# A change to a kernel

A Trainium2 kernel in Tile. Each change is traced through the code before it is run; then its result is given, and at the end why.

## The inputs

From the reference program:

~~~python
D_MODEL = 1024
BATCH = 1
SEQ = 256
DEPTH = 2
N_MIXERS = 2
N_A_LAYERS = (DEPTH + 1) // 2
N_B_LAYERS = DEPTH // 2
EPS = 1e-6
D_FF = ((8 * D_MODEL // 3 + 127) // 128) * 128
A_DK = 128
A_DV = 128
A_HEADS = D_MODEL // A_DK
A_CONV = 4
A_CHUNK = 64
B_HD = 64
B_HEADS = D_MODEL // B_HD
B_KV_HEADS = 4
B_WINDOW = 128
B_BLOCK = 128
DEPTH_2 = 1
HEAD_DIM = 64
ATTN_Q_HEADS = D_MODEL // (2 * HEAD_DIM)
ATTN_KV_HEADS = ATTN_Q_HEADS // 4
ATTN_GROUP = ATTN_Q_HEADS // ATTN_KV_HEADS
ATTN_WIDTH = ATTN_Q_HEADS * HEAD_DIM
KV_WIDTH = ATTN_KV_HEADS * HEAD_DIM
WINDOW = 128
BLOCK = 128
ROPE_THETA = 500000.0
ROT_DIM = HEAD_DIM // 4
RWKV_HEADS = D_MODEL // (2 * HEAD_DIM)
RWKV_WIDTH = RWKV_HEADS * HEAD_DIM
DECAY_RANK = 64
ICLR_RANK = 64
GATE_RANK = 128
N_BRANCH = 2
D_FF_2 = 4 * D_MODEL
PLE_DIM = 256
NORM_EPS = 1e-6
GN_EPS = 64e-5
O_Q = 0
O_K = O_Q + ATTN_WIDTH
O_V = O_K + KV_WIDTH
O_RWKV = O_V + KV_WIDTH
O_GATE = O_RWKV + RWKV_COLS
_drawn_inputs = setup_inputs
def setup_inputs(seed=0):
    out = dict(first_inputs(seed))
    for name, value in second_inputs(seed + 1).items():
        if name != "x":
            out[name + "_2"] = value
    return out
def setup_inputs(seed=0):
    import zlib
    import numpy as np
    out = dict(_drawn_inputs(seed))
    spreads = {}
    factors = {'ffn1_norm': 3.741,
     'ffn2_norm': 4.946,
     'a_out_norm': 4.998,
     'b_sinks': 8.577,
     'q_norm_2': 8.0,
     'k_norm_2': 8.0,
     'sink_2': 8.0,
     'w2_2': 4.435,
     'k_k_2': 4.038,
     'k_a_2': 3.266,
     'lnx_w_2': 3.857,
     'lnx_b_2': 8.0,
     'norm_ple_2': 26.328,
     'b_b_in': 6.519,
     'b_b_out': 6.877}
    for name, (base, spread) in spreads.items():
        noise = np.random.default_rng([zlib.crc32(name.encode()), seed]).standard_normal(out[name].shape)
        drawn = base * np.exp(spread * noise) if base else spread * noise
        out[name] = __import__('jax').numpy.asarray(drawn.astype(out[name].dtype))
    for name, factor in factors.items():
        out[name] = (out[name] * factor).astype(out[name].dtype)
    return out
~~~

## The kernel

This version passes the check below. Parts that the changes do not touch are left out, as marked.

~~~python
from contextlib import ExitStack
import numpy as np
import concourse.bass as bass
import concourse.tile as tile
from concourse import mybir
F32 = mybir.dt.float32
F32R = mybir.dt.float32r
AF = mybir.ActivationFunctionType
ALU = mybir.AluOpType
PSUM = bass.MemoryType.PSUM
P = 128
D = 1024
KT = D // P
NFF = 22
EPS = 1e-6
NEG = -1e30
VEC_COLS = {}
def _vec_layout():
    at = 0
    for name, n in (
        ("ffn1_0", 8), ("ffn1_1", 8), ("mix_0", 8), ("mix_1", 8), ("ffn2_0", 8), ("ffn2_1", 8),
        ("norm_mix", 8), ("norm_ffn", 8), ("norm_ple", 8), ("conv", 96), ("b_qk", 10),
        ("mu", 14), ("a0", 8), ("k_k", 4), ("k_a", 4), ("r_k", 8), ("final", 8),
    ):
        VEC_COLS[name] = (at, n)
        at += n
    return at
VEC_N = _vec_layout()
ROW_COLS = {}
def _row_layout():
    at = 0
    for name, n in (
        ("final", 1024), ("b_out", 1024), ("b_v", 256), ("out_norm", 128), ("dt", 8), ("A_log", 8),
        ("sinks_b", 16), ("sink_2", 8), ("w0", 1024),
        ("lnx_w", 512), ("lnx_b", 512), ("qk_norm", 640),
    ):
        ROW_COLS[name] = (at, n)
        at += n
    return at
ROW_N = _row_layout()
# ... lines 41 to 78 left out
        at = 0
# ... lines 80 to 84 left out
CONSTS, CONST_COLS = _consts()
def program(tc, a, out, stages=None):
    with ExitStack() as ctx:
        _program(ctx, tc, a, out, stages)
def _program(ctx, tc, a, out, stages):
    nc = tc.nc
    def on(name):
        return stages is None or name in stages
    cpool = ctx.enter_context(tc.tile_pool(name="const", bufs=1))
    wpool = ctx.enter_context(tc.tile_pool(name="weights", bufs=1))
    hpool = ctx.enter_context(tc.tile_pool(name="acts", bufs=1))
    psA = ctx.enter_context(tc.tile_pool(name="psA", bufs=4, space=PSUM))
    psB = ctx.enter_context(tc.tile_pool(name="psB", bufs=4, space=PSUM))
    def bank(pool=None):
        pool = pool or psB
        return pool.tile([P, 512], F32, tag="A" if pool is psA else "B", name="bank")
    x = [[cpool.tile([P, 512], F32, tag=f"x{h}{n}", name=f"x{h}{n}") for n in range(2)] for h in range(2)]
# ... lines 102 to 105 left out
    def consts(pool, group):
        v = a["c_" + group]
        cst[group] = pool.tile(list(v.shape), F32, tag="c_" + group, name="c_" + group)
        nc.sync.dma_start(cst[group], v)
    consts(cpool, "base")
    vec = cpool.tile([P, VEC_N], F32, tag="vec", name="vec")
    nc.sync.dma_start(vec, a["vec"])
    def C(name):
        g, o, n = CONST_COLS[name]
        return cst[g][:, o:o + n]
    def V(name):
        o, n = VEC_COLS[name]
        return vec[:, o:o + n]
    def load_row(pool, name, tag=None):
        o, n = ROW_COLS[name]
        t = pool.tile([P, n], F32, tag=tag or "row_" + name, name="row_" + name)
        nc.sync.dma_start(t, a["rows"][0, o:o + n].partition_broadcast(P))
        return t
    ident, ones = C("ident"), C("ones")
    mhalf = cpool.tile([P, 16], F32, tag="mhalf", name="mhalf")
    nc.vector.memset(mhalf, -0.5)
    def weights(ap):
        n = ap.shape[-1]
        raw = wpool.tile([P, n], F32, tag="raw", bufs=4, name="raw")
        nc.sync.dma_start(raw, ap)
        hi = wpool.tile([P, n], F32R, tag="wh", bufs=5, name="wh")
        lo = wpool.tile([P, n], F32R, tag="wl", bufs=5, name="wl")
        nc.scalar.copy(hi, raw)
        nc.vector.tensor_tensor(lo, raw, hi.bitcast(F32), ALU.subtract)
        return hi, lo
    def mm3(o, l, r, start, stop, **kw):
        nc.tensor.matmul(o, l[0], r[0], start=start, stop=False, **kw)
        nc.tensor.matmul(o, l[0], r[1], start=False, stop=False, **kw)
        nc.tensor.matmul(o, l[1], r[0], start=False, stop=stop, **kw)
    def mm(o, lhsT, rhs, start=True, stop=True, **kw):
        nc.tensor.matmul(o, lhsT, rhs, start=start, stop=stop, **kw)
    def rsqrt(o, in_, n):
        nc.gpsimd.tensor_tensor(o, in_, mhalf[:, :n], ALU.pow)
    def split_act(src, n, tag="aT", bufs=3):
        hi = hpool.tile([P, n], F32R, tag=tag + "h", bufs=bufs, name="ah")
        lo = hpool.tile([P, n], F32R, tag=tag + "l", bufs=bufs, name="al")
        nc.scalar.copy(hi, src)
        nc.vector.tensor_tensor(lo, src, hi.bitcast(F32), ALU.subtract)
        return hi, lo
    def norm_T(wn):
        hT = []
        for kp in range(KT // 2):
            ps = bank()
            for q in range(2):
                k = 2 * kp + q
                for h in range(2):
                    c = k % 4
                    nc.tensor.transpose(ps[:, q * 256 + h * P:q * 256 + (h + 1) * P],
                                        x[h][k // 4][:, c * P:(c + 1) * P], ident)
            for q in range(2):
                k = 2 * kp + q
                hi = hpool.tile([P, 256], F32R, tag="hTh", bufs=8, name="hTh")
                lo = hpool.tile([P, 256], F32R, tag="hTl", bufs=8, name="hTl")
                src = ps[:, q * 256:(q + 1) * 256]
                nc.scalar.activation(hi, src, AF.Copy, scale=wn[:, k:k + 1])
                nc.vector.scalar_tensor_tensor(lo, src, wn[:, k:k + 1], hi.bitcast(F32), ALU.mult, ALU.subtract)
                hT.append((hi, lo))
        return hT
    def norm_stats():
        st = hpool.tile([P, 8], F32, tag="nstat", bufs=2, name="nstat")
        for n in range(2):
            for h in range(2):
                junk = hpool.tile([P, 512], F32, tag="junk", bufs=1, name="junk")
                nc.scalar.activation(junk, x[h][n], AF.Square, accum_out=st[:, n * 2 + h:n * 2 + h + 1])
        nc.vector.tensor_tensor(st[:, 4:6], st[:, 0:2], st[:, 2:4], ALU.add)
        nc.vector.tensor_scalar(st[:, 4:6], st[:, 4:6], 1.0 / D, EPS, ALU.mult, ALU.add)
        rstd = hpool.tile([P, 2], F32, tag="rstd", bufs=2, name="rstd")
        rsqrt(rstd, st[:, 4:6], 2)
        return rstd
    def across(rstd):
        ps = bank()
        for h in range(2):
            dg = hpool.tile([P, P], F32, tag="dg", bufs=2, name="dg")
            nc.vector.tensor_scalar(dg, ident, rstd[:, h:h + 1], None, ALU.mult)
            mm(ps[:, h * P:(h + 1) * P], ones, dg)
        rb = hpool.tile([P, 256], F32, tag="rb", bufs=2, name="rb")
        nc.scalar.copy(rb, ps[:, :256])
        return rb
    def norm(wn):
        hT = norm_T(wn)
        rstd = norm_stats()
        return hT, rstd, across(rstd)
    def token_major(hT, blocks, n, pool=None):
        accs = [bank(pool) for _ in range(2)]
        per = 1024 // n
        for i, ap in enumerate(blocks):
            w = weights(ap)
            for q in range(per):
                k = per * i + q
                for h in range(2):
                    mm3(accs[h][:, :n], [t[:, h * P:(h + 1) * P] for t in hT[k]],
                        [t[:, q * n:(q + 1) * n] for t in w], k == 0, k == len(hT) - 1)
        return accs
    def channel_major(hT, ap, pool=None):
        w = weights(ap)
        ps = bank(pool)[:, :256]
        for k in range(KT):
            mm3(ps, [t[:, k * P:(k + 1) * P] for t in w], hT[k], k == 0, k == KT - 1)
        return ps
    class Residual:
        def __init__(self, total, scale=None, hold=3):
            self.acc = [[bank(psA) for _ in range(2)] for _ in range(2)]
            self.total, self.scale, self.hold = total, scale, hold
            self.i, self.held = 0, []
        def _mms(self, i, aT, w, n):
            for h in range(2):
                mm3(self.acc[h][n], [t[:, h * P:(h + 1) * P] for t in aT],
                    [t[:, n * 512:(n + 1) * 512] for t in w], i == 0, i == self.total - 1)
        def add(self, aT, w):
            i = self.i
            self.i += 1
            if i < self.total - self.hold:
                for n in range(2):
                    self._mms(i, aT, w, n)
                return
            self.held.append((i, aT, w))
            if self.i == self.total:
                for n in range(2):
                    for e in self.held:
                        self._mms(*e, n)
                    for h in range(2):
                        if self.scale is None:
                            nc.vector.tensor_tensor(x[h][n], self.acc[h][n], x[h][n], ALU.add)
                        else:
                            sc = self.scale if isinstance(self.scale, float) else self.scale[:, h:h + 1]
                            nc.vector.scalar_tensor_tensor(x[h][n], self.acc[h][n], sc, x[h][n], ALU.mult, ALU.add)
    def ffn(w, wn):
        hT, rstd, rb = norm(wn)
        half = hpool.tile([P, 2], F32, tag="half", bufs=2, name="half")
        nc.vector.tensor_scalar(half, rstd, 0.5, None, ALU.mult)
        res = Residual(NFF, half)
        pend = None
        for j in range(NFF):
            g, u, d = (weights(w[j, :, i * 1024:(i + 1) * 1024]) for i in range(3))
            ps = bank()
            for k in range(KT):
                for i, t in enumerate((g, u)):
                    mm3(ps[:, i * 256:(i + 1) * 256], [z[:, k * P:(k + 1) * P] for z in t], hT[k],
                        k == 0 and i == 0, k == KT - 1, skip_group_check=True)
            gs = hpool.tile([P, 256], F32, tag="gs", bufs=2, name="gs")
            nc.vector.tensor_tensor(gs, ps[:, 0:256], rb, ALU.mult)
            nc.scalar.activation(gs, gs, AF.Silu)
            av = hpool.tile([P, 256], F32, tag="av", bufs=2, name="av")
            nc.vector.tensor_tensor(av, ps[:, 256:512], gs, ALU.mult)
            if pend:
                res.add(*pend)
            pend = (split_act(av, 256), d)
        res.add(*pend)
    def tri_inverse(pool, L, nu, masks, sign, transposed):
        def bc(m):
            return m.unsqueeze(1).to_broadcast([P, nu, P])
        def t4(tag, bufs=2):
            return pool.tile([P, nu, P], F32, tag=tag, bufs=bufs, name=tag)
        def flat(ps):
            return ps[:, :nu * P].rearrange("p (u s) -> p u s", u=nu)
        op = ALU.subtract if sign > 0 else ALU.add
        X, Y = t4("X", 2 if transposed else 4), t4("Y", 3 if transposed else 2)
        Lm = t4("Lm")
        nc.vector.tensor_tensor(Lm, L, bc(masks[0]), ALU.mult)
        nc.vector.tensor_tensor(X, bc(ident), Lm, op)
        ps = bank()
        for u in range(nu):
            nc.tensor.transpose(ps[:, u * P:(u + 1) * P], Lm[:, u], ident)
        nc.vector.tensor_tensor(Y, bc(ident), flat(ps), op)
        for l in range(1, len(masks)):
            last = l == len(masks) - 1
            Lm = t4("Lm")
            nc.vector.tensor_tensor(Lm, L, bc(masks[l]), ALU.mult)
# ... lines 279 to 281 left out
            T = t4("T")
            nc.scalar.copy(T, flat(ps))
            psx = psy = None
            if transposed or not last:
                psy = bank()
                for u in range(nu):
                    mm(psy[:, u * P:(u + 1) * P], X[:, u], T[:, u])
            if not transposed or not last:
                psx = bank()
                for u in range(nu):
                    mm(psx[:, u * P:(u + 1) * P], T[:, u], X[:, u])
            for M, ps in ((X, psx), (Y, psy)):
                if ps is not None:
                    nc.vector.tensor_tensor(M, M, flat(ps), op)
        return Y if transposed else X
    def deltanet():
        H = 8
        SC = P ** -0.5
        hT, rstd, rb = norm(V("mix_0"))
        with tc.tile_pool(name="delta", bufs=1) as dp:
            def tl(shape, tag, bufs=1, dt=F32):
                return dp.tile([P] + list(shape), dt, tag=tag, bufs=bufs, name=tag)
            def col(tag):
                return tl([2, H], "c_" + tag)
            def flat(t):
                return t.rearrange("p c h -> p (c h)")
            consts(dp, "delta")
            onw, dt, alog = (load_row(dp, n) for n in ("out_norm", "dt", "A_log"))
            wba = tl([KT * 16], "wba")
            nc.sync.dma_start(wba, a["a_w_ba"])
            wbah, wbal = tl([KT * 16], "wbah", dt=F32R), tl([KT * 16], "wbal", dt=F32R)
            nc.scalar.copy(wbah, wba)
            nc.vector.tensor_tensor(wbal, wba, wbah.bitcast(F32), ALU.subtract)
            hrstd = tl([2], "hrstd")
            nc.vector.tensor_scalar(hrstd, rstd, 0.5, None, ALU.mult)
            ps = bank()
            for k in range(KT):
                mm3(ps[:16, :256], [t[:, k * 16:(k + 1) * 16] for t in (wbah, wbal)], hT[k], k == 0, k == KT - 1)
            baT = dp.tile([16, 256], F32, tag="baT", name="baT")
            nc.scalar.copy(baT, ps[:16, :256])
            ps = bank()
            for c in range(2):
                nc.tensor.transpose(ps[:, c * 16:(c + 1) * 16], baT[:, c * P:(c + 1) * P], ident[:16, :16])
            ba = tl([2, 16], "ba")
            for c in range(2):
                nc.vector.tensor_scalar(ba[:, c], ps[:, c * 16:(c + 1) * 16], rstd[:, c:c + 1], None, ALU.mult)
            beta, e, g, z = (col(n) for n in ("beta", "e", "g", "z"))
            nc.scalar.activation(beta, ba[:, :, 0:8], AF.Tanh, scale=0.5)
            nc.vector.tensor_scalar(beta, beta, 0.5, 0.5, ALU.mult, ALU.add)
            nc.vector.tensor_tensor(z, ba[:, :, 8:16], dt.unsqueeze(1).to_broadcast([P, 2, H]), ALU.add)
            nc.vector.scalar_tensor_tensor(e, z, -1.0, z, ALU.mult, ALU.min)
            nc.scalar.activation(e, e, AF.Exp)
            nc.scalar.activation(alog, alog, AF.Exp)
            nc.scalar.activation(e, e, AF.Ln, bias=ones[:, 0:1])
            nc.vector.scalar_tensor_tensor(z, z, 0.0, e, ALU.max, ALU.add)
            nc.vector.scalar_tensor_tensor(g, z, -1.0, alog.unsqueeze(1).to_broadcast([P, 2, H]), ALU.mult, ALU.mult)
            ps = bank()
            mm(ps[:, 0:16], C("tri"), flat(g))
# ... lines 340 to 343 left out
            nc.vector.tensor_tensor(flat(kd), ps[:, 16:32], flat(G), ALU.subtract)
            nc.scalar.activation(kd, kd, AF.Exp)
            nc.scalar.activation(eG, G, AF.Exp)
            conv = V("conv").rearrange("p (t j) -> p t j", j=4)
            v3 = lambda y: y.rearrange("p (c t) -> p c t", c=2)
            vu = lambda y: y.rearrange("p (u t) -> p u t", t=P)
            pairs = []
            def decays(pr):
                gt = tl([2, 2, P], "gt")
                nc.vector.tensor_tensor(gt, C("tri").unsqueeze(1).unsqueeze(1).to_broadcast([P, 2, 2, P]),
                                        g[:, :, 2 * pr:2 * pr + 2].unsqueeze(3).to_broadcast([P, 2, 2, P]), ALU.mult)
                ps = bank()
                mm(ps, ones, gt.rearrange("p c h t -> p (c h t)"))
                GA, GL = tl([4, P], "GA", 2), tl([4, P], "GL", 2)
                for dst, m, bias, scale in ((GA, "maskA", nG, 1.0), (GL, "maskL", G, -1.0)):
                    gm = tl([4, P], "gm", 2)
                    nc.vector.tensor_tensor(gm, vu(ps), C(m).unsqueeze(1).to_broadcast([P, 4, P]), ALU.add)
                    for u in range(4):
                        h = 2 * pr + u % 2
                        nc.scalar.activation(dst[:, u], gm[:, u], AF.Exp, bias=bias[:, u // 2, h:h + 1], scale=scale)
                return GA, GL
            def project(h, i, dst):
                ps = channel_major(hT, a["a_w_qkv"][h, i], psA)
                xp = tl([260], "xp", 2)
                nc.vector.memset(xp[:, 0:3], 0.0)
                nc.vector.tensor_tensor(xp[:, 3:259], ps, rb, ALU.mult)
                acc = tl([256], "cacc", 2)
                cw = conv[:, i * 8 + h]
                nc.scalar.activation(acc, xp[:, 0:256], AF.Copy, scale=cw[:, 0:1])
                for j in range(1, 4):
                    nc.vector.scalar_tensor_tensor(acc, xp[:, j:j + 256], cw[:, j:j + 1], acc, ALU.mult, ALU.add)
                th = tl([256], "th", 2)
                nc.scalar.activation(th, acc, AF.Tanh, scale=0.5)
                nc.vector.scalar_tensor_tensor(dst, v3(th), 1.0, v3(acc), ALU.add, ALU.mult)
            for pr in range(4):
                GA, GL = decays(pr)
                KQ = tl([2, 2, 2, P], "KQ", 2)
# ... lines 381 to 383 left out
                for hh in range(2):
# ... lines 385 to 414 left out
                    for c in range(2):
                        nc.vector.scalar_tensor_tensor(L4[:, 2 * c + hh], pk4[:, c, 0], b2[:, c, hh:hh + 1],
                                                       GL[:, 2 * c + hh], ALU.mult, ALU.mult)
                    hv = lambda t: t.rearrange("p (c e) s -> p c e s", c=2)[:, :, hh]
                    nc.vector.tensor_tensor(hv(AT), pk4[:, :, 1], hv(GA), ALU.mult)
                Y = tri_inverse(dp, L4, 4, [C(f"lev{l}") for l in range(7)], 1, True)
                U = tl([4, P], "U", 2)
                O = tl([4, P], "O", 4)
                cs4 = tl([2, 2], "cs4", 4)
                pairs.append((O, cs4))
                ps = bank()
                for hh in range(2):
# ... lines 427 to 440 left out
                for hh in range(2):
                    nc.scalar.activation(qs[:, hh], ps1[:, 256 + hh * P:256 + (hh + 1) * P], AF.Copy,
                                         scale=eG[:, 1, 2 * pr + hh:2 * pr + hh + 1])
                ps2 = bank()
                for hh in range(2):
                    mm(ps2[:, hh * P:(hh + 1) * P], Y[:, 2 + hh], R[:, 2 + hh])
                nc.scalar.copy(U[:, 2:4], vu(ps2[:, 0:256]))
                po = bank()
                for u in range(4):
                    mm(po[:, u * P:(u + 1) * P], AT[:, u], U[:, u])
                nc.scalar.copy(O[:, 0:2], vu(po[:, 0:256]))
                nc.vector.tensor_tensor(O[:, 2:4], vu(po[:, 256:512]), qs, ALU.add)
                ssq, m4 = tl([2, 2], "ssq", 2), tl([2, 2], "m4", 2)
                for u in range(4):
                    junk = tl([P], "junk2")
                    nc.scalar.activation(junk, O[:, u], AF.Square, accum_out=ssq[:, u // 2, u % 2:u % 2 + 1])
                rqp = rq[:, :, 2 * pr:2 * pr + 2]
                nc.vector.tensor_tensor(m4, rqp, rqp, ALU.mult)
                nc.vector.tensor_tensor(m4, m4, ssq, ALU.mult)
                nc.vector.tensor_scalar(m4, m4, 1.0 / P, EPS, ALU.mult, ALU.add)
                rsqrt(flat(m4), flat(m4), 4)
                nc.vector.scalar_tensor_tensor(cs4, m4, 0.5, rqp, ALU.mult, ALU.mult)
            res = Residual(KT)
            for n in range(2):
                accs = token_major(hT, [a["a_w_z"][n, i] for i in range(4)], 512)
                zs = [tl([4, P], t, 2) for t in ("GA", "GL")]
                for h in range(2):
                    tz, zr = tl([4, P], "gm", 2), tl([4, P], "gm", 2)
                    nc.scalar.activation(tz, vu(accs[h]), AF.Tanh, scale=hrstd[:, h:h + 1])
                    nc.vector.scalar_tensor_tensor(zr, vu(accs[h]), rstd[:, h:h + 1],
                                                   onw.unsqueeze(1).to_broadcast([P, 4, P]), ALU.mult, ALU.mult)
                    nc.vector.scalar_tensor_tensor(zs[h], tz, 1.0, zr, ALU.add, ALU.mult)
                for i in range(4):
                    h = 4 * n + i
                    O, cs4 = pairs[h // 2]
                    ps = bank()
                    for c in range(2):
                        ont = tl([P], "ont", 2)
                        nc.vector.scalar_tensor_tensor(ont, O[:, 2 * c + h % 2], cs4[:, c, h % 2:h % 2 + 1],
                                                       zs[c][:, i], ALU.mult, ALU.mult)
                        nc.tensor.transpose(ps[:, c * P:(c + 1) * P], ont, ident)
                    res.add(split_act(ps[:, :256], 256), weights(a["a_w_out"][h]))
    def sliding_window():
        hT, rstd, rb = norm(V("mix_1"))
        with tc.tile_pool(name="swa", bufs=1) as sp:
            def tl(shape, tag, bufs=1, dt=F32):
                return sp.tile([P] + list(shape), dt, tag=tag, bufs=bufs, name=tag)
            consts(sp, "swa")
            bv, bo, sk = (load_row(sp, n) for n in ("b_v", "b_out", "sinks_b"))
            for n in range(2):
                for h in range(2):
                    nc.gpsimd.tensor_tensor(x[h][n], x[h][n], bo[:, n * 512:(n + 1) * 512], ALU.add)
            nsk = tl([16], "nsk")
            nc.vector.tensor_scalar(nsk, sk, -1.0, None, ALU.mult)
            bqk = V("b_qk")
            def project(t, dst):
                ps = channel_major(hT, a["b_w_qk"][t], psA)
                tmp = tl([256], "ptmp", 2)
                nc.vector.tensor_tensor(tmp, ps, rb, ALU.mult)
                nc.scalar.activation(dst, tmp, AF.Identity, bias=bqk[:, t:t + 1])
            kT = [tl([256], f"kT{i}") for i in range(2)]
            for i in range(2):
                project(8 + i, kT[i])
            acc = token_major(hT, [a["b_w_v"][i] for i in range(2)], 256, psA)
            v = tl([2, 256], "v")
            for c in range(2):
                nc.vector.scalar_tensor_tensor(v[:, c], acc[c][:, :256], rstd[:, c:c + 1], bv, ALU.mult, ALU.add)
            res = None
            outs = []
            for i in range(2):
                po = [None, None]
                den = tl([2, 8], "den", 2)
                nm = tl([8, 2], "nm", 2)
                pend = []
                for g in range(4):
                    qT = tl([256], "qT", 2)
                    project(i * 4 + g, qT)
                    for e in range(2):
                        kv, j = 2 * i + e, e * 4 + g
                        hd = kv * 4 + g
                        r = slice(e * 64, e * 64 + 64)
                        ps = bank()
                        mm(ps[:, 0:128], qT[r, 0:P], kT[i][r, 0:P])
                        mm(ps[:, 128:384], qT[r, P:256], kT[i][r, :])
                        sm = tl([384], "sm", 2)
                        mx = tl([2], "mx", 2)
                        band = C("band")
                        nc.vector.tensor_tensor_reduce(out=sm[:, 0:128], in0=ps[:, 0:128], in1=band[:, 128:256], scale=1.0,
                                                       scalar=-3e38, op0=ALU.add, op1=ALU.max, accum_out=mx[:, 0:1])
                        nc.vector.tensor_tensor_reduce(out=sm[:, 128:384], in0=ps[:, 128:384], in1=band, scale=1.0,
                                                       scalar=-3e38, op0=ALU.add, op1=ALU.max, accum_out=mx[:, 1:2])
                        nc.vector.tensor_scalar(nm[:, j], mx, -0.125, nsk[:, hd:hd + 1], ALU.mult, ALU.min)
                        pr = tl([384], "pr", 3)
                        for b, (lo, hi) in enumerate(((0, 128), (128, 384))):
                            nc.scalar.activation(pr[:, lo:hi], sm[:, lo:hi], AF.Exp, scale=0.125, bias=nm[:, j, b:b + 1],
                                                 accum_out=den[:, b, j:j + 1])
                        pt = bank()
                        for w in range(3):
                            nc.tensor.transpose(pt[:, w * P:(w + 1) * P], pr[:, w * P:(w + 1) * P], ident)
                        prT = tl([384], "prT", 3)
                        nc.vector.tensor_copy(prT, pt[:, :384])
                        if po[0] is None:
                            po = [bank(psA) for _ in range(2)]
                        vs = slice(kv * 64, kv * 64 + 64)
                        os_ = slice(j * 64, j * 64 + 64)
                        mm(po[0][:, os_], prT[:, 0:P], v[:, 0, vs])
                        mm(po[1][:, os_], prT[:, P:256], v[:, 0, vs], True, False)
                        mm(po[1][:, os_], prT[:, 256:384], v[:, 1, vs], False, True)
                es = tl([2, 8], "es", 2)
                for b in range(2):
                    nc.vector.tensor_tensor(es[:, b], sk[:, i * 8:i * 8 + 8], nm[:, :, b], ALU.add)
                nc.scalar.activation(es, es, AF.Exp)
                nc.vector.tensor_tensor(den, den, es, ALU.add)
                nc.vector.reciprocal(den, den)
                for b in range(2):
                    o = tl([8, 64], "o", 4)
                    nc.vector.tensor_tensor(o, po[b].rearrange("p (j d) -> p j d", j=8),
                                            den[:, b].unsqueeze(2).to_broadcast([P, 8, 64]), ALU.mult)
                    outs.append(o.rearrange("p j d -> p (j d)"))
            res = Residual(KT)
            for k in range(KT):
                i, c = k // 4, k % 4
                ps = bank()
                for b in range(2):
                    nc.tensor.transpose(ps[:, b * P:(b + 1) * P], outs[2 * i + b][:, c * P:(c + 1) * P], ident)
                res.add(split_act(ps[:, :256], 256), weights(a["b_w_out"][k]))
    def sub_pool(name):
        pool = tc.tile_pool(name=name, bufs=1)
        class Sub:
            def __enter__(self):
                self.pool = pool.__enter__()
                return self
            def __exit__(self, *e):
                return pool.__exit__(*e)
            def __call__(self, shape, tag, bufs=1, dt=F32):
                return self.pool.tile([P] + list(shape), dt, tag=tag, bufs=bufs, name=tag)
        return Sub()
    c4 = lambda y: y.rearrange("p (c t) -> p c t", c=4)
    h8 = lambda y: y.rearrange("p (h s) -> p h s", h=8)
    b8 = lambda y: y.unsqueeze(2).to_broadcast([P, 8, 64])
    outer, inner = slice(0, 4, 3), slice(1, 3)
    CHUNK_COL = {("o", 0): 0, ("i", 0): 1, ("i", 1): 2, ("o", 1): 3}
    def second_mixer():
        wc = hpool.tile([P, 8], F32, tag="wc", bufs=1, name="wc")
        nc.vector.tensor_tensor(wc, V("final"), V("norm_mix"), ALU.mult)
        hT = norm_T(wc)
        r1 = norm_stats()
        with sub_pool("fin") as fp:
            fin = load_row(fp.pool, "final")
            for n in range(2):
                for h in range(2):
                    nc.vector.scalar_tensor_tensor(x[h][n], x[h][n], r1[:, h:h + 1], fin[:, n * 512:(n + 1) * 512],
                                                   ALU.mult, ALU.mult)
        if stages is not None and stages[-1] == "fn":
            return
        r2 = norm_stats()
        rstd = hpool.tile([P, 2], F32, tag="rstd2", bufs=1, name="rstd2")
        nc.vector.tensor_tensor(rstd, r1, r2, ALU.mult)
        rb = across(rstd)
        with sub_pool("attn_out") as keep:
            attn = gqa(keep, hT, rstd)
            with sub_pool("rwkv") as keep2:
                rw = rwkv(keep2, hT, rb)
                merge(hT, rstd, attn, rw)
    def shifted(pt, hT, rb, t, dst):
        ps = channel_major(hT, a["w_rwkv"][t], psA)
        zp = pt([258], "zp", 2)
        nc.vector.memset(zp[:, 0:258:257], 0.0)
        nc.vector.tensor_tensor(zp[:, 1:257], ps, rb, ALU.mult)
        zm = pt([256], "zm")
        nc.scalar.activation(zm, zp[:, 1:257], AF.Copy, scale=omm[:, t:t + 1])
        zn = pt([256], "zn", 2)
        nc.vector.tensor_tensor(zn, zp[:, 0:256], zp[:, 2:258], ALU.add)
        nc.vector.scalar_tensor_tensor(dst, zn, hmu[:, t:t + 1], zm, ALU.mult, ALU.add)
    def rwkv(keep, hT, rb):
        BK = [[keep([2, 4, 64], f"BK{t}{d}") for d in range(2)] for t in range(4)]
        AR = [[keep([2, 4, 64], f"AR{t}{d}") for d in range(2)] for t in range(4)]
# ... lines 618 to 624 left out
        py = [bank(psA) for _ in range(2)]
# ... lines 626 to 632 left out
    omm = cpool.tile([P, 14], F32, tag="omm", name="omm")
    hmu = cpool.tile([P, 14], F32, tag="hmu", name="hmu")
    nc.vector.tensor_scalar(omm, V("mu"), -1.0, 1.0, ALU.mult, ALU.add)
    nc.vector.tensor_scalar(hmu, V("mu"), 0.5, None, ALU.mult)
    def rwkv_prep(pt, hT, rb, BK, AR, sf, vtok, bon, gl):
# ... lines 638 to 644 left out
        EH = float(np.exp(-0.5) / 2)
# ... lines 646 to 728 left out
        nc.scalar.activation(gl, gl, AF.Tanh, scale=0.5)
        nc.vector.tensor_scalar(gl, gl, 0.5, 0.5, ALU.mult, ALU.add)
    def rwkv_scan(st, BK, AR, sf, vtok, py):
# ... lines 732 to 738 left out
        S = st([4, 2, P], "S")
        nc.gpsimd.memset(S, 0.0)
        for i in range(4):
# ... lines 742 to 745 left out
            def both(M, t, d):
                c = cs[d]
                return M[t][d][:, c // 2, 2 * (c % 2):2 * (c % 2) + 2].rearrange("p w s -> p (w s)")
            def part(M, t, d, which):
                c = cs[d]
                return M[t][d][:, c // 2, CHUNK_COL[(which, c % 2)]]
            M = [st([8, P], "M", 3) for _ in range(2)]
            Z = Zs[par]
# ... lines 754 to 763 left out
            UV = [st([512], "UV", 3) for _ in range(2)]
# ... lines 765 to 773 left out
            X = [tri_inverse(st.pool, Z[g], 4, [C(f"lev{par}{l}") for l in range(6)], -1, False) for g in range(2)]
# ... lines 775 to 787 left out
            R = st([512], "R")
# ... lines 789 to 813 left out
    def rwkv_post(pt, py, vtok, bon, gl, rw):
# ... lines 815 to 817 left out
        for m in range(2):
# ... lines 819 to 835 left out
            nc.vector.tensor_tensor(yc, yc, pg, ALU.mult)
    def merge(hT, rstd, attn, rw):
        with sub_pool("merge") as pt:
            hrstd = pt([2], "hrstd")
# ... lines 840 to 866 left out
            for k in range(KT):
# ... lines 868 to 870 left out
                res.add(split_act(ps[:, :256], 256), weights(a["w_out"][k]))
    def gqa(keep, hT, rstd):
        outs = [keep([512], f"ao{m}") for m in range(2)]
        with sub_pool("gqa") as tl:
            gqa_body(tl, hT, rstd, outs)
        return outs
    def gqa_body(tl, hT, rstd, outs):
        consts(tl.pool, "gqa")
        qkn, sk = load_row(tl.pool, "qk_norm"), load_row(tl.pool, "sink_2")
        nsk = tl([8], "nsk")
# ... lines 881 to 884 left out
        vs = []
# ... lines 886 to 947 left out
    def ffn_relu2():
        hT = norm_T(V("norm_ffn"))
        rstd = norm_stats()
        sq = hpool.tile([P, 2], F32, tag="half", bufs=2, name="half")
        nc.vector.tensor_tensor(sq, rstd, rstd, ALU.mult)
        res = Residual(32, sq)
        pend = None
        for j in range(32):
            ps = channel_major(hT, a["w_ff1"][j])
            d = weights(a["w_ff2"][j])
            r = hpool.tile([P, 256], F32, tag="gs", bufs=2, name="gs")
            nc.scalar.activation(r, ps, AF.Relu)
            av = hpool.tile([P, 256], F32, tag="av", bufs=2, name="av")
# ... lines 961 to 965 left out
    def ple():
        with tc.tile_pool(name="ple", bufs=1) as sp:
            pT = sp.tile([P, 512], F32, tag="pT", name="pT")
# ... lines 969 to 972 left out
            for n in range(2):
                pw = []
                acc = token_major(ps_, [a["w_ple"][n]], 512, psA)
                for h in range(2):
                    t = sp.tile([P, 512], F32, tag="pw", bufs=4, name="pw")
# ... lines 978 to 980 left out
                for h in range(2):
                    g = sp.tile([P, 512], F32, tag="pg", bufs=2, name="pg")
# ... lines 983 to 1008 left out
def pack(inputs):
    A = {k: np.asarray(v) for k, v in inputs.items()}
    o = {"x": A["x"][0], **CONSTS}
    def tiles(w, n):
        K, N = w.shape
        return w.reshape(K // P, P, N // n, n).transpose(2, 0, 1, 3)
    def pieces(w, n, per):
        t = tiles(w, n)
        B, KK = t.shape[:2]
        return t.reshape(B, KK // per, per, P, n).transpose(0, 1, 3, 2, 4).reshape(B, KK // per, P, per * n)
    def glu(gu, down):
        g = np.stack([pieces(w, P, KT)[:, 0] for w in (gu[:, :NFF * P], gu[:, NFF * P:])], axis=2)
        return np.concatenate([g.reshape(NFF, P, 2 * D), down.reshape(NFF, P, D)], axis=2)
# ... lines 1022 to 1034 left out
    B = {k[:-2]: v for k, v in A.items() if k.endswith("_2")}
    w = B["w_in"][0]
    q2 = np.concatenate([np.arange(64) + 64 * hd for t in range(4) for hd in (t, 4 + t)])
# ... lines 1038 to 1053 left out
    def put(name, v):
        at, n = VEC_COLS[name]
        vec[:, at:at + n] = v
    def cols(v):
        return v.reshape(-1, P).T
# ... lines 1059 to 1069 left out
    def putr(name, v):
        at, n = ROW_COLS[name]
        row[0, at:at + n] = v.reshape(-1)
# ... lines 1073 to 1083 left out
    putr("qk_norm", np.concatenate([np.tile(B["q_norm"][0], 8), np.tile(B["k_norm"][0], 2)]))
    o["vec"], o["rows"] = vec, row
    return {k: np.ascontiguousarray(v) for k, v in o.items()}
def kernel(**inputs):
# ... lines 1088 to 1091 left out
    for name, v in pack(inputs).items():
        arrays[f"in_{name}_dram"] = v
        aps[name] = nc.dram_tensor(f"in_{name}_dram", v.shape, mybir.dt.from_np(v.dtype), kind="ExternalInput").ap()
    out = nc.dram_tensor("out_0_dram", (256, D), F32, kind="ExternalOutput").ap()
# ... lines 1096 to 1100 left out
~~~

## The check

Each version is built for the chip and then run in the instruction-level simulator with its race detector on. The run must end, and the outputs must be finite and agree with the reference within bounds. A version can fail by a data race, a semaphore race, a deadlock, NaN or inf, wrong values, a read of memory that it has not written, or a refusal by the build. The simulator fills memory that was never written with NaN and refuses most reads of bytes that still belong to an earlier tile. Tile gives a tile its slot at its first write; tiles of one tag take their slots in the order in which the code first writes them, while other ready work may be reordered; a deadlock over slots is found when the kernel is built.

## Change 1, to the kernel above

~~~diff
--- before.py
+++ after.py
@@ -188,10 +188,9 @@
         return rb
     def norm(wn):
         hT = norm_T(wn)
-        rstd = norm_stats()
-        return hT, rstd, across(rstd)
+        return hT, norm_stats()
     def token_major(hT, blocks, n, pool=None):
-        accs = [bank(pool) for _ in range(2)]
+        accs = [bank(pool or psA) for _ in range(2)]
         per = 1024 // n
         for i, ap in enumerate(blocks):
             w = weights(ap)
@@ -209,7 +208,7 @@
         return ps
     class Residual:
         def __init__(self, total, scale=None, hold=3):
-            self.acc = [[bank(psA) for _ in range(2)] for _ in range(2)]
+            self.acc = None
             self.total, self.scale, self.hold = total, scale, hold
             self.i, self.held = 0, []
         def _mms(self, i, aT, w, n):
@@ -219,6 +218,8 @@
         def add(self, aT, w):
             i = self.i
             self.i += 1
+            if self.acc is None:
+                self.acc = [[bank(psA) for _ in range(2)] for _ in range(2)]
             if i < self.total - self.hold:
                 for n in range(2):
                     self._mms(i, aT, w, n)
@@ -235,7 +236,8 @@
                             sc = self.scale if isinstance(self.scale, float) else self.scale[:, h:h + 1]
                             nc.vector.scalar_tensor_tensor(x[h][n], self.acc[h][n], sc, x[h][n], ALU.mult, ALU.add)
     def ffn(w, wn):
-        hT, rstd, rb = norm(wn)
+        hT, rstd = norm(wn)
+        rb = None
         half = hpool.tile([P, 2], F32, tag="half", bufs=2, name="half")
         nc.vector.tensor_scalar(half, rstd, 0.5, None, ALU.mult)
         res = Residual(NFF, half)
@@ -247,6 +249,8 @@
                 for i, t in enumerate((g, u)):
                     mm3(ps[:, i * 256:(i + 1) * 256], [z[:, k * P:(k + 1) * P] for z in t], hT[k],
                         k == 0 and i == 0, k == KT - 1, skip_group_check=True)
+            if rb is None:
+                rb = across(rstd)
             gs = hpool.tile([P, 256], F32, tag="gs", bufs=2, name="gs")
             nc.vector.tensor_tensor(gs, ps[:, 0:256], rb, ALU.mult)
             nc.scalar.activation(gs, gs, AF.Silu)
@@ -297,7 +301,7 @@
     def deltanet():
         H = 8
         SC = P ** -0.5
-        hT, rstd, rb = norm(V("mix_0"))
+        hT, rstd = norm(V("mix_0"))
         with tc.tile_pool(name="delta", bufs=1) as dp:
             def tl(shape, tag, bufs=1, dt=F32):
                 return dp.tile([P] + list(shape), dt, tag=tag, bufs=bufs, name=tag)
@@ -317,6 +321,7 @@
             ps = bank()
             for k in range(KT):
                 mm3(ps[:16, :256], [t[:, k * 16:(k + 1) * 16] for t in (wbah, wbal)], hT[k], k == 0, k == KT - 1)
+            rb = across(rstd)
             baT = dp.tile([16, 256], F32, tag="baT", name="baT")
             nc.scalar.copy(baT, ps[:16, :256])
             ps = bank()
@@ -460,28 +465,27 @@
                 nc.vector.tensor_scalar(m4, m4, 1.0 / P, EPS, ALU.mult, ALU.add)
                 rsqrt(flat(m4), flat(m4), 4)
                 nc.vector.scalar_tensor_tensor(cs4, m4, 0.5, rqp, ALU.mult, ALU.mult)
-            res = Residual(KT)
+            zs = [[tl([4, P], t, 2) for t in ("GA", "GL")] for _ in range(2)]
             for n in range(2):
                 accs = token_major(hT, [a["a_w_z"][n, i] for i in range(4)], 512)
-                zs = [tl([4, P], t, 2) for t in ("GA", "GL")]
                 for h in range(2):
                     tz, zr = tl([4, P], "gm", 2), tl([4, P], "gm", 2)
                     nc.scalar.activation(tz, vu(accs[h]), AF.Tanh, scale=hrstd[:, h:h + 1])
                     nc.vector.scalar_tensor_tensor(zr, vu(accs[h]), rstd[:, h:h + 1],
                                                    onw.unsqueeze(1).to_broadcast([P, 4, P]), ALU.mult, ALU.mult)
-                    nc.vector.scalar_tensor_tensor(zs[h], tz, 1.0, zr, ALU.add, ALU.mult)
-                for i in range(4):
-                    h = 4 * n + i
-                    O, cs4 = pairs[h // 2]
-                    ps = bank()
-                    for c in range(2):
-                        ont = tl([P], "ont", 2)
-                        nc.vector.scalar_tensor_tensor(ont, O[:, 2 * c + h % 2], cs4[:, c, h % 2:h % 2 + 1],
-                                                       zs[c][:, i], ALU.mult, ALU.mult)
-                        nc.tensor.transpose(ps[:, c * P:(c + 1) * P], ont, ident)
-                    res.add(split_act(ps[:, :256], 256), weights(a["a_w_out"][h]))
+                    nc.vector.scalar_tensor_tensor(zs[n][h], tz, 1.0, zr, ALU.add, ALU.mult)
+            res = Residual(KT)
+            for h in range(H):
+                O, cs4 = pairs[h // 2]
+                ps = bank()
+                for c in range(2):
+                    ont = tl([P], "ont", 2)
+                    nc.vector.scalar_tensor_tensor(ont, O[:, 2 * c + h % 2], cs4[:, c, h % 2:h % 2 + 1],
+                                                   zs[h // 4][c][:, h % 4], ALU.mult, ALU.mult)
+                    nc.tensor.transpose(ps[:, c * P:(c + 1) * P], ont, ident)
+                res.add(split_act(ps[:, :256], 256), weights(a["a_w_out"][h]))
     def sliding_window():
-        hT, rstd, rb = norm(V("mix_1"))
+        hT, rstd = norm(V("mix_1"))
         with tc.tile_pool(name="swa", bufs=1) as sp:
             def tl(shape, tag, bufs=1, dt=F32):
                 return sp.tile([P] + list(shape), dt, tag=tag, bufs=bufs, name=tag)
@@ -493,70 +497,87 @@
             nsk = tl([16], "nsk")
             nc.vector.tensor_scalar(nsk, sk, -1.0, None, ALU.mult)
             bqk = V("b_qk")
+            rb = None
             def project(t, dst):
+                nonlocal rb
                 ps = channel_major(hT, a["b_w_qk"][t], psA)
+                if rb is None:
+                    rb = across(rstd)
                 tmp = tl([256], "ptmp", 2)
                 nc.vector.tensor_tensor(tmp, ps, rb, ALU.mult)
                 nc.scalar.activation(dst, tmp, AF.Identity, bias=bqk[:, t:t + 1])
             kT = [tl([256], f"kT{i}") for i in range(2)]
-            for i in range(2):
-                project(8 + i, kT[i])
-            acc = token_major(hT, [a["b_w_v"][i] for i in range(2)], 256, psA)
             v = tl([2, 256], "v")
+            band = C("band")
+            den, nm = tl([2, 16], "den"), tl([16, 2], "nm")
+            po = {}
+            outs = []
+            def scores(i, g, e, qT):
+                j = i * 8 + e * 4 + g
+                r = slice(e * 64, e * 64 + 64)
+                ps = bank()
+                mm(ps[:, 0:128], qT[r, 0:P], kT[i][r, 0:P])
+                mm(ps[:, 128:384], qT[r, P:256], kT[i][r, :])
+                sm, mx = tl([384], "sm", 2), tl([2], "mx", 2)
+                nc.vector.tensor_tensor_reduce(out=sm[:, 0:128], in0=ps[:, 0:128], in1=band[:, 128:256], scale=1.0,
+                                               scalar=-3e38, op0=ALU.add, op1=ALU.max, accum_out=mx[:, 0:1])
+                nc.vector.tensor_tensor_reduce(out=sm[:, 128:384], in0=ps[:, 128:384], in1=band, scale=1.0,
+                                               scalar=-3e38, op0=ALU.add, op1=ALU.max, accum_out=mx[:, 1:2])
+                nc.vector.tensor_scalar(nm[:, j], mx, -0.125, nsk[:, j:j + 1], ALU.mult, ALU.min)
+                pr = tl([384], "pr", 3)
+                for b, (lo, hi) in enumerate(((0, 128), (128, 384))):
+                    nc.scalar.activation(pr[:, lo:hi], sm[:, lo:hi], AF.Exp, scale=0.125, bias=nm[:, j, b:b + 1],
+                                         accum_out=den[:, b, j:j + 1])
+                return i, g, e, pr
+            def turn(i, g, e, pr):
+                pt = bank()
+                for w in range(3):
+                    nc.tensor.transpose(pt[:, w * P:(w + 1) * P], pr[:, w * P:(w + 1) * P], ident)
+                prT = tl([384], "prT", 3)
+                nc.vector.tensor_copy(prT, pt[:, :384])
+                return i, g, e, prT
+            def values(i, g, e, prT):
+                kv, j = 2 * i + e, e * 4 + g
+                if i not in po:
+                    po[i] = [bank(psA) for _ in range(2)]
+                vs, os_ = slice(kv * 64, kv * 64 + 64), slice(j * 64, j * 64 + 64)
+                mm(po[i][0][:, os_], prT[:, 0:P], v[:, 0, vs])
+                mm(po[i][1][:, os_], prT[:, P:256], v[:, 0, vs], True, False)
+                mm(po[i][1][:, os_], prT[:, 256:384], v[:, 1, vs], False, True)
+                if (e, g) == (1, 3):
+                    c8 = slice(i * 8, i * 8 + 8)
+                    es = tl([2, 8], "es", 2)
+                    for b in range(2):
+                        nc.vector.tensor_tensor(es[:, b], sk[:, c8], nm[:, c8, b], ALU.add)
+                    nc.scalar.activation(es, es, AF.Exp)
+                    nc.vector.tensor_tensor(es, den[:, :, c8], es, ALU.add)
+                    nc.vector.reciprocal(es, es)
+                    for b in range(2):
+                        o = tl([8, 64], "o", 4)
+                        nc.vector.tensor_tensor(o, po[i][b].rearrange("p (j d) -> p j d", j=8),
+                                                es[:, b].unsqueeze(2).to_broadcast([P, 8, 64]), ALU.mult)
+                        outs.append(o.rearrange("p j d -> p (j d)"))
+            project(8, kT[0])
+            acc = token_major(hT, [a["b_w_v"][i] for i in range(2)], 256)
             for c in range(2):
                 nc.vector.scalar_tensor_tensor(v[:, c], acc[c][:, :256], rstd[:, c:c + 1], bv, ALU.mult, ALU.add)
-            res = None
-            outs = []
+            q1, q2 = [], []
+            def advance(n1, n2):
+                while len(q2) > n2:
+                    values(*q2.pop(0))
+                while len(q1) > n1:
+                    q2.append(turn(*q1.pop(0)))
             for i in range(2):
-                po = [None, None]
-                den = tl([2, 8], "den", 2)
-                nm = tl([8, 2], "nm", 2)
-                pend = []
                 for g in range(4):
                     qT = tl([256], "qT", 2)
                     project(i * 4 + g, qT)
+                    if (i, g) == (0, 2):
+                        project(9, kT[1])
                     for e in range(2):
-                        kv, j = 2 * i + e, e * 4 + g
-                        hd = kv * 4 + g
-                        r = slice(e * 64, e * 64 + 64)
-                        ps = bank()
-                        mm(ps[:, 0:128], qT[r, 0:P], kT[i][r, 0:P])
-                        mm(ps[:, 128:384], qT[r, P:256], kT[i][r, :])
-                        sm = tl([384], "sm", 2)
-                        mx = tl([2], "mx", 2)
-                        band = C("band")
-                        nc.vector.tensor_tensor_reduce(out=sm[:, 0:128], in0=ps[:, 0:128], in1=band[:, 128:256], scale=1.0,
-                                                       scalar=-3e38, op0=ALU.add, op1=ALU.max, accum_out=mx[:, 0:1])
-                        nc.vector.tensor_tensor_reduce(out=sm[:, 128:384], in0=ps[:, 128:384], in1=band, scale=1.0,
-                                                       scalar=-3e38, op0=ALU.add, op1=ALU.max, accum_out=mx[:, 1:2])
-                        nc.vector.tensor_scalar(nm[:, j], mx, -0.125, nsk[:, hd:hd + 1], ALU.mult, ALU.min)
-                        pr = tl([384], "pr", 3)
-                        for b, (lo, hi) in enumerate(((0, 128), (128, 384))):
-                            nc.scalar.activation(pr[:, lo:hi], sm[:, lo:hi], AF.Exp, scale=0.125, bias=nm[:, j, b:b + 1],
-                                                 accum_out=den[:, b, j:j + 1])
-                        pt = bank()
-                        for w in range(3):
-                            nc.tensor.transpose(pt[:, w * P:(w + 1) * P], pr[:, w * P:(w + 1) * P], ident)
-                        prT = tl([384], "prT", 3)
-                        nc.vector.tensor_copy(prT, pt[:, :384])
-                        if po[0] is None:
-                            po = [bank(psA) for _ in range(2)]
-                        vs = slice(kv * 64, kv * 64 + 64)
-                        os_ = slice(j * 64, j * 64 + 64)
-                        mm(po[0][:, os_], prT[:, 0:P], v[:, 0, vs])
-                        mm(po[1][:, os_], prT[:, P:256], v[:, 0, vs], True, False)
-                        mm(po[1][:, os_], prT[:, 256:384], v[:, 1, vs], False, True)
-                es = tl([2, 8], "es", 2)
-                for b in range(2):
-                    nc.vector.tensor_tensor(es[:, b], sk[:, i * 8:i * 8 + 8], nm[:, :, b], ALU.add)
-                nc.scalar.activation(es, es, AF.Exp)
-                nc.vector.tensor_tensor(den, den, es, ALU.add)
-                nc.vector.reciprocal(den, den)
-                for b in range(2):
-                    o = tl([8, 64], "o", 4)
-                    nc.vector.tensor_tensor(o, po[b].rearrange("p (j d) -> p j d", j=8),
-                                            den[:, b].unsqueeze(2).to_broadcast([P, 8, 64]), ALU.mult)
-                    outs.append(o.rearrange("p j d -> p (j d)"))
+                        advance(1, 1)
+                        q1.append(scores(i, g, e, qT))
+            advance(0, 0)
+            advance(0, 0)
             res = Residual(KT)
             for k in range(KT):
                 i, c = k // 4, k % 4
~~~

### Trace

1. The hunks in order.
 - `norm` returns two values, without `across`.
 - `token_major` defaults to psA (tag "A", 4 banks).
 - `Residual` takes its four psA banks at the first `add`.
 - `ffn` calls `across` after the j=0 matmuls (psB bank; tags "dg", "rb").
 - `deltanet` calls `across` after the ba matmuls.
 - Its z phase fills `zs[n][h]` for both n (tags GA, GL, gm) before any `res.add`.
 - `sliding_window` makes `rb` lazily and widens `den` to [2,16] and `nm` to [16,2], each with one buffer.
 - It splits each head into `scores`, `turn` and `values` through queues `q1` and `q2`, makes `kT[1]` at (0,2), and keeps `po` as a dict.

2. Does a printed caller still unpack three values? `ffn`, `deltanet` and `sliding_window` all use `hT, rstd = norm(...)`. `second_mixer` and `ffn_relu2` call `norm_T` and `norm_stats`. The rest of `ple`, `merge`, `gqa_body` and the rwkv functions is partly left out, so calls there cannot be checked.

3. Is `rb` bound before use in `ffn`? At j=0, `if rb is None: rb = across(rstd)` precedes the read in `tensor_tensor(gs, ps[:, 0:256], rb, ...)`; at j=1 to 21 it stays bound. `across` holds one psB bank beside `ps`, two of four. Its bank is freed by `nc.scalar.copy(rb, ps[:, :256])`, which depends on nothing that waits for `ps`.

4. The first `res.add` in `ffn` comes at j=1. The object stays in `res`, and `_mms` reads `self.acc` only after `if self.acc is None` has filled it. Start is `i == 0` on each of the four banks, as separate tiles. For the last trips, i=19, 20 and 21 are held: three d weights, and at j=21 d19, d20, g, u and d make five against `bufs=5`. The diff leaves that count alone, and in `ffn` the order of writes to tag "raw" also stays.

5. In `deltanet`, `ps[:16, :256]` is live while `across` takes a second psB bank; then `baT` is copied. `rb` is local to `deltanet` and bound before `project` is called in the pair loop. `rstd` comes from `norm_stats` before that.

6. Could GA or GL run out? Each has 2 slots. `zs` makes two GA and two GL tiles. The first writes are zs[0][0] and zs[0][1], then zs[1][0] and zs[1][1], so per tag the order is n=0 then n=1. The older GA/GL tiles from pr=2 and pr=3 have their last readers, `L4` and `hv(AT)`, earlier in the code, and none of those reads a `zs` tile. So both slots come free, and the four stay live with nobody else asking.

7. Tag gm: `tz` and `zr` take both slots for one h; the final `scalar_tensor_tensor` into `zs[n][h]` frees them for the next h. The chain always moves, in order.

8. psA in the z phase: n=0 takes two banks, n=1 two more, total four. `Residual` then needs four. The accs are freed by the Tanh and `zr` instructions, which need no residual bank. Under the old order the residual could hold all four while `token_major` ran for n=1, which is why psB was used; the new loop places every `res.add` after both `token_major` calls. No cycle arises in these lines.

9. Indices: for h=0, `zs[0][c][:, 0]`; h=3, `zs[0][c][:, 3]`; h=4, `zs[1][c][:, 0]`; h=7, `zs[1][c][:, 3]`. The old form had h = 4n+i with `zs[c][:, i]`, the same elements. `O` and `cs4` keep four slots for four pairs. The held entries are i=5, 6, 7: three split_act tiles for `bufs=3`, three weights of five.

10. Hidden default callers of `token_major`: it could matter if `merge` called it between `res.add` calls. Lines 840 to 866 are left out; the printed adds sit in a later `for k in range(KT)` loop, whose lines 868 to 870 are also left out. This remains unread, not a finding.

11. `sliding_window` names: `rb = None` precedes `nonlocal rb`; `project(8, kT[0])` binds it. `band` is taken after `consts(sp, "swa")`. `v` is written for c=0 and 1 before the first `values`. psA holds one projection bank and two accs.

12. `kT[1]`: written at (0,2); first read by `scores(1, 0, ...)`. `kT[0]` is written before `scores(0, 0, 0)`. `qT` with two slots: its two `scores` calls directly follow, and `project(9)` between them uses only `ptmp` and psA.

13. Queue by hand.
 - Trips 1 and 2 only append: q1=[s0,s1].
 - Trip 3 turns s0, then q1=[s1,s2], q2=[t0].
 - Trip 4: q2=[t0,t1], q1=[s2,s3].
 - Trip 5 runs values t0, turns s2, appends s4.
 - After trip 16, q1=[s14,s15] and q2=[t12,t13].
 - The first `advance(0, 0)` consumes t12, t13 and turns s14, s15; the second consumes those. All 16 heads finish.

14. Slots: at a new `pr`, at most one untaken older `pr` plus one just turned remain, within three. `prT` reaches two pending, and `values` precedes `turn` in `advance`, so three suffice. psB banks for `ps` and `pt` are freed by vector reads with no dependence on later banks.

15. `po`: `values` for (0, 3, 1) emits the normalisation at once, before any i=1 values. While `po[0]` holds two banks, projections of i=1 take one at a time. `po[1]` needs two; two for `po[0]`, two for `po[1]` and a waiting projection would make five. Is that a cycle? Freeing `po[0]` needs `es`, `den`, `nm` of columns 0 to 7 and the last i=0 matmuls, all written earlier in code, so it closes.

16. Columns: old hd = (2i+e)*4+g = 8i+4e+g, equal to the new j, so `nsk[:, j:j + 1]` and `sk[:, c8]` agree. At (e,g)=(1,3), all eight columns of `c8` are written: g runs outermost and e=1, g=3 is last. `nm[:, c8, b]` is [P,8]; `den[:, :, c8]` is [P,2,8], matching `es`. Later i=1 writes hit columns 8 to 15.

17. PSUM start flags: the Trainium skill (PSUM page) states that `first_mm` clears bits of the whole bank on the quadrants written. Could the start for the next head fall between the pair on `po[i][1]`? The pair shares `prT`; the second needs `v[:, 1]`, written before any query projection is even emitted. The next head's start needs a later `prT`. So the second matmul is ready with the first and comes ahead in code.

18. Row halves e=0 and e=1 now issue with fewer instructions between. The skill (PSUM page) forbids different row tiles in one bank at once; `ps = bank()` per call gives different live banks, and a reused bank awaits its vector readers.

19. Weighing: no printed line gives a fault. The riskiest access is the longer-lived `po[0]` beside i=1 projections and `po[1]` in four psA banks; it is closed by the normalisation emitted inside `if (e, g) == (1, 3)`. The residual doubt is in hidden default `token_major` calls. The forecast is a pass.

Verdict before the run: it passes the check (chance of passing: 86 in 100).

### Result

The version passed the check.

## Why change 1 passed

A near version deadlocked:

~~~text
DeadlockException: Deadlock detected!
Tile bank_4510 (needed by I-4518, InstMatmult from kernel.py::137) is waiting for a slot of tag 'A' of pool 'psA' (bufs=4); all of that tag's slots are held by bank_4407, bank_4408, bank_4409, bank_4410.
Tile wh_4638 (needed by I-4640, InstTensorCopy from kernel.py::133) is waiting for a slot of tag 'wh' (without tag= or offset=, a tile's tag is its name) of pool 'weights' (bufs=5); all of that tag's slots are held by wh_4514, wh_4532, wh_4550, wh_4568, wh_4609.
[cut]
~~~

From that version to this one:

~~~diff
--- before.py
+++ after.py
@@ -466,8 +466,7 @@
                 rsqrt(flat(m4), flat(m4), 4)
                 nc.vector.scalar_tensor_tensor(cs4, m4, 0.5, rqp, ALU.mult, ALU.mult)
-            res = Residual(KT)
+            zs = [[tl([4, P], t, 2) for t in ("GA", "GL")] for _ in range(2)]
             for n in range(2):
                 accs = token_major(hT, [a["a_w_z"][n, i] for i in range(4)], 512)
-                zs = [tl([4, P], t, 2) for t in ("GA", "GL")]
                 for h in range(2):
                     tz, zr = tl([4, P], "gm", 2), tl([4, P], "gm", 2)
@@ -475,15 +474,15 @@
                     nc.vector.scalar_tensor_tensor(zr, vu(accs[h]), rstd[:, h:h + 1],
                                                    onw.unsqueeze(1).to_broadcast([P, 4, P]), ALU.mult, ALU.mult)
-                    nc.vector.scalar_tensor_tensor(zs[h], tz, 1.0, zr, ALU.add, ALU.mult)
-                for i in range(4):
-                    h = 4 * n + i
-                    O, cs4 = pairs[h // 2]
-                    ps = bank()
-                    for c in range(2):
-                        ont = tl([P], "ont", 2)
-                        nc.vector.scalar_tensor_tensor(ont, O[:, 2 * c + h % 2], cs4[:, c, h % 2:h % 2 + 1],
-                                                       zs[c][:, i], ALU.mult, ALU.mult)
-                        nc.tensor.transpose(ps[:, c * P:(c + 1) * P], ont, ident)
-                    res.add(split_act(ps[:, :256], 256), weights(a["a_w_out"][h]))
+                    nc.vector.scalar_tensor_tensor(zs[n][h], tz, 1.0, zr, ALU.add, ALU.mult)
+            res = Residual(KT)
+            for h in range(H):
+                O, cs4 = pairs[h // 2]
+                ps = bank()
+                for c in range(2):
+                    ont = tl([P], "ont", 2)
+                    nc.vector.scalar_tensor_tensor(ont, O[:, 2 * c + h % 2], cs4[:, c, h % 2:h % 2 + 1],
+                                                   zs[h // 4][c][:, h % 4], ALU.mult, ALU.mult)
+                    nc.tensor.transpose(ps[:, c * P:(c + 1) * P], ont, ident)
+                res.add(split_act(ps[:, :256], 256), weights(a["a_w_out"][h]))
     def sliding_window():
         hT, rstd = norm(V("mix_1"))
~~~

The place that could most easily break is the z phase of `deltanet`. `token_major(hT, ..., 512)` now takes two tag "A" banks of `psA` per n, because of `bank(pool or psA)`, and `Residual` needs four of that pool's four. The version passes because `res.add` first runs in `for h in range(H)`, after both `token_major` calls. The Tanh and `zr` reads free the accumulators and need no residual bank. The cost is four live `zs` tiles, which fit two GA and two GL slots.

The near version ran `res.add` inside `for n in range(2)`. After n=0, four adds had run, and the first of them had taken all four residual banks, likely `bank_4407` to `bank_4410`. They are freed only at the eighth add, which needs `zs` of n=1, which needs `bank_4510`, likely an accumulator of the second `token_major`. That is the cycle. The `wh` line follows from it: the five held tiles are likely the four `a_w_z[1, i]` blocks and `a_w_out[4]`, with `wh_4638` for the next one.

In the kernel before the change, the residual's hold on `psA` was harmless, because `token_major` defaulted to `psB`. The rule that a slot is taken at first write is stated under "The check"; that the tiles of a tag share its `bufs` slots is in the message. The build stopped, so nothing reached a chip.

The trace in hindsight. Step 8 decided it: two accumulators per n, four for the residual, and every `res.add` after both calls. It also named why the old order was safe with `psB`.

Step 12 is false where it says `project(9)` "uses only `ptmp` and psA": `channel_major` calls `weights`, so it also takes `raw`, `wh` and `wl`, and it writes `kT[1]`. The order it concludes still holds.

Step 18 is false where it says that the row halves "now issue with fewer instructions between". In code order that is so only for the first two pairs of heads. From the third pair on, `advance(1, 1)` puts three `values` matmuls and three transposes between the two `scores` calls, as many as the old loop had. Its argument from separate banks does not need the claim.

Steps 2 and 10 rested on left-out lines. Step 17 inferred an issue order from readiness and code order. The pass settles those doubts for this build and simulator only.

To carry over. When a change moves accumulators into a PSUM pool that a long-lived accumulation group fills completely, check that no acquisition falls between that group's first write and its last, if the last depends on it.
